# A change to a kernel

A Trainium2 kernel in raw Bass. Each change is traced through the code before it is run; then its result is given, and at the end why.

## The inputs

From the reference program:

~~~python
D_MODEL = 1024
BATCH = 1
SEQ = 512
DEPTH = 2
DEC_BATCH = 8
DEC_SEQ = 8
PAST_LEN = 2048
PAGE_SIZE = 128
D_MIX = D_MODEL
HEAD_DIM = 64
D_ATTN = D_MIX // 2
N_HEADS_A = D_ATTN // HEAD_DIM
ROPE_THETA = 500000.0
IDX_HEADS = 8
IDX_DIM = 64
TOPK_MAX = 256
Q_BLOCK = 128
D_POOL = D_MIX // 4
POOL_WINDOWS = (2, 4, 8, 16)
N_POOL_GROUPS = len(POOL_WINDOWS)
POOL_GROUP_DIM = D_POOL // N_POOL_GROUPS
POOL_STATE = max(POOL_WINDOWS) - 1
D_SGU = D_MIX - D_ATTN - D_POOL
SGU_HEADS = 4
SGU_HEAD_DIM = D_SGU // SGU_HEADS
CHUNK = 128
EPS = 1e-6
NEG_INF = -1e30
IN_SPLIT = (D_ATTN, D_ATTN, D_ATTN, IDX_HEADS * IDX_DIM, IDX_DIM, IDX_HEADS, D_ATTN,
            D_POOL, D_POOL, D_SGU, D_SGU, D_SGU)
IN_OFFSETS = tuple(int(o) for o in np.cumsum(IN_SPLIT)[:-1])
D_IN = int(sum(IN_SPLIT))
kernel_name = 'hybrid_dsa_pool_sgu_decode_step'
_drawn_inputs = setup_inputs
def setup_inputs(seed: int = 0) -> dict:
    key = jax.random.key(seed)
    ks = jax.random.split(key, 16)
    f32 = jnp.float32
    n_pages = PAST_LEN // PAGE_SIZE
    n_used = DEC_BATCH * n_pages
    n_pool = (n_used * 5) // 4
    page_table = jax.random.permutation(ks[0], n_pool)[:n_used].reshape(DEC_BATCH, n_pages).astype(jnp.int32)
    nrm = lambda k, s: jax.random.normal(k, s, f32)
    x_prompt = nrm(ks[1], (BATCH, SEQ, D_MODEL))
    x_sample = nrm(ks[2], (DEC_BATCH, DEC_SEQ, D_MODEL))
    cache_k = nrm(ks[3], (DEPTH, n_pool, PAGE_SIZE, N_HEADS_A, HEAD_DIM))
    cache_v = nrm(ks[4], (DEPTH, n_pool, PAGE_SIZE, N_HEADS_A, HEAD_DIM))
    cache_kidx = nrm(ks[5], (DEPTH, n_pool, PAGE_SIZE, IDX_DIM))
    state_pool = nrm(ks[6], (DEPTH, DEC_BATCH, POOL_STATE, D_POOL))
    norm_pre = 1.0 + 0.05 * nrm(ks[7], (DEPTH, D_MODEL))
    w_in = nrm(ks[8], (DEPTH, D_MODEL, D_IN)) * D_MODEL ** -0.5
    pool_w = nrm(ks[9], (DEPTH, N_POOL_GROUPS, POOL_GROUP_DIM, POOL_GROUP_DIM)) * POOL_GROUP_DIM ** -0.5
    pool_scale = 1.0 + 0.1 * nrm(ks[10], (DEPTH, D_POOL))
    sgu_w = nrm(ks[11], (DEPTH, SGU_HEADS, CHUNK, CHUNK)) * CHUNK ** -0.5
    sgu_b = 1.0 + 0.05 * nrm(ks[12], (DEPTH, SGU_HEADS, CHUNK))
    sgu_norm = 1.0 + 0.05 * nrm(ks[13], (DEPTH, D_SGU))
    w_out = nrm(ks[14], (DEPTH, D_MIX, D_MODEL)) * D_MIX ** -0.5
    norm_post = 1.0 + 0.05 * nrm(ks[15], (DEPTH, D_MODEL))
    return {'x_prompt': x_prompt, 'x_sample': x_sample, 'cache_k': cache_k, 'cache_v': cache_v,
            'cache_kidx': cache_kidx, 'state_pool': state_pool, 'page_table': page_table,
            'norm_pre': norm_pre, 'w_in': w_in, 'pool_w': pool_w, 'pool_scale': pool_scale,
            'sgu_w': sgu_w, 'sgu_b': sgu_b, 'sgu_norm': sgu_norm, 'w_out': w_out, 'norm_post': norm_post}
def setup_inputs(seed=0):
    import zlib
    import numpy as np
    out = dict(_drawn_inputs(seed))
    spreads = {}
    factors = {}
    for name, (base, spread) in spreads.items():
        noise = np.random.default_rng([zlib.crc32(name.encode()), seed]).standard_normal(out[name].shape)
        drawn = base * np.exp(spread * noise) if base else spread * noise
        out[name] = __import__('jax').numpy.asarray(drawn.astype(out[name].dtype))
    for name, factor in factors.items():
        out[name] = (out[name] * factor).astype(out[name].dtype)
    return out
~~~

## The kernel

This version passes the check below. Parts that the changes do not touch are left out, as marked.

~~~python
from contextlib import ExitStack
import numpy as np
import concourse.bass as bass
from concourse import mybir
F32 = mybir.dt.float32
I32 = mybir.dt.int32
BF16 = mybir.dt.bfloat16
ALU = mybir.AluOpType
ACT = mybir.ActivationFunctionType
AX_X = mybir.AxisListType.X
D = 1024
DEPTH = 2
SEQ = 512
NB, TQ = 8, 8
PAST = 2048
PAGE = 128
NPG = PAST // PAGE
H, HD = 8, 64
DA = H * HD
DP = 256
# ... lines 21 to 23 left out
EPS = 1e-6
BIG = 1e30
P = 128
NS = NB * TQ
NROW = SEQ + NS
PT_TILES = SEQ // P
ST = PT_TILES
# ... lines 31 to 36 left out
NCH = NPG // 4
BITS = 31
HK = PAST // 2
HKN = HK + NS
# ... lines 41 to 48 left out
def _pack():
    parts = []
    def add(name, a):
        a = np.asarray(a, np.float32)
        a = a.reshape(a.shape[0], -1)
        full = np.zeros((P, a.shape[1]), np.float32)
# ... lines 55 to 61 left out
    for rt in range(PT_TILES):
# ... lines 63 to 93 left out
    sp, sh, sr, sq = pr // 32, (pr // 16) % 2, (pr // TQ) % 2, pr % TQ
# ... lines 95 to 117 left out
SP_KEYS = (((2, 0), (2, 2), (3, 0), (3, 2), (2, 1), (2, 3), (3, 1)), ((2, 0), (3, 0), (2, 2), (3, 2), (2, 1), (3, 1), (2, 3), (3, 3)))
POOL_KEYS = (((0, 0), (0, 2), (1, 0), (0, 1), (0, 3), (1, 1)), ((0, 0), (0, 2), (0, 1), (0, 3)))
ACT_KEYS = (((1, 2), (3, 3), (1, 3)), ((1, 0), (1, 2), (1, 1), (1, 3)))
# ... lines 121 to 134 stand in the diff
    tiles[3 + l:3 + l] = [("z", l, "qi", ST)]
    tiles += [("z", l, "qi", 0), ("z", l, "qi", 1), ("z", l, "q", ST), ("z", l, "qi", 2), ("z", l, "qi", 3)]
    tiles += [("z", l, "q", rt) for rt in range(PT_TILES)]
# ... lines 138 to 141 left out
    at = {t[2:]: n for n, t in enumerate(tiles)}
    n_out = len(tiles)
    tiles += [("out", l, rt, j) for rt, j in OUTS[l]]
    slots = [([], [], [], [], []) for _ in tiles]
    FRONT, ROWS_A, COLS, ROWS_B, BACK = range(5)
    def put(n, part, *steps, layer=l):
# ... lines 148 to 158 stand in the diff
        put(0, FRONT, ("norm", 3))
        put(1, FRONT, ("xT", ST))
        put(2, FRONT, ("xT", 3))
        for n, s in enumerate(KEY_STEPS[1][4:]):
            put(n, BACK, s)
    put(at["kg", ST] + 2, FRONT, ("kis",), ("whx",))
    put(at["qi", ST] + 1, FRONT, ("qis",))
    for (name, rt), n in at.items():
        if name in ("kg", "qi", "q", "k"):
            put(n, FRONT, ("rope", "ki" if name == "kg" else name, rt))
    put(at["kg", ST], FRONT, ("wexp",))
    put(at["q", ST], FRONT, ("sgus",))
    for rt in range(PT_TILES):
        put(at["qi", rt] + 1 + (rt >= 2), FRONT, ("T", "qi", rt))
# ... lines 173 to 179 stand in the diff
    for name in ("q", "k"):
        for rt in range(PT_TILES):
            put(at[name, rt] + 2, FRONT, ("T", name, rt))
    put(14, BACK, ("silu", "ys"))
# ... lines 184 to 191 left out
    for rt in RTP:
# ... lines 193 to 195 left out
        put(n, ROWS_A if n in LOGITS_FIRST else ROWS_B, ("L", i, c))
# ... lines 197 to 199 left out
    for kind, p in PAGE_SEQ:
        for j in range(NCH):
            n = places.pop(0)
            put(n, COLS, (kind, p, j))
# ... lines 204 to 215 stand in the diff
        put(n2, part2, *[("mk", p, j) for j in range(3, NCH + 1)], ("mx", p))
        put(n3, ROWS_B, ("exp", p))
    pairs = [(i, c) for i in range(1, PT_TILES) for c in range(NC4)]
    for (n, part), (i, c) in zip(PI_PLACES, pairs):
        put(n, part, ("pi", i, c))
# ... lines 221 to 224 left out
    for i, n, a, b in ((1, 20, 0, 6), (1, 21, 6, 12), (1, 22, 12, 16), (2, 22, 0, 3), (2, 23, 3, 11), (2, 24, 11, 16),
                       (3, 24, 0, 2), (3, 25, 2, 6), (3, 26, 6, 10), (3, 27, 10, 14), (3, 28, 14, 16)):
        put(n, BACK, ("psel", i, a, b))
    put(29, BACK, ("pmask",))
    for rt in RTP:
        put(at["uv", rt], BACK, ("ln", rt))
# ... lines 231 to 238 stand in the diff
        put(n + 1, COLS, ("pl", rt))
        put(n + 2, COLS if rt == ST else FRONT, ("py", rt))
        if rt != ST:
            put(n + 3, FRONT, ("yT", rt))
    put(34, BACK, ("silu", "ga"))
    for i, n in enumerate((34, 35, 38, 42)):
# ... lines 245 to 255 stand in the diff
            put(n, FRONT, ("P2", i, c))
    last = {rt: n_out + max(m for m, o in enumerate(OUTS[l]) if o[0] == rt) for rt in RTP}
    for rt in RES[l]:
        if l + 1 == DEPTH and rt == ST:
# ... lines 260 to 273 left out
        for part in parts:
            steps += part
    return steps
STEPS = [s for l in range(DEPTH) for s in _layer(l)]
# ... lines 278 to 285 left out
PAGE_NO = {s: n for n, s in enumerate(PAGES)}
TILES_OF = {}
for _s in STEPS:
    if _s[0] == "z":
        TILES_OF.setdefault((_s[1], CHUNK[_s[2]][0]), []).append(_s)
# ... lines 291 to 299 stand in the diff
    if kind == "P2":
        return [("P",) + s[1:] + (1,)]
# ... lines 302 to 305 left out
    kind = s[0]
    if kind in ("qis", "kis", "whx", "sgus", "H", "mk", "yo", "pl", "sg", "py", "gT", "gaS", "yT"):
        return [s]
    if kind in ("xT", "L"):
# ... lines 310 to 315 left out
    bank, before, last, n = {}, {}, {2: None, 3: None, 6: None}, 0
# ... lines 317 to 348 left out
def _weights_in():
    full, count = [], [0, 0]
# ... lines 351 to 363 left out
def build(nc, x_prompt, x_sample, k_pages_t, v_pages_n, kidx_t, state_pool, page_order, norm_pre_t, w_in, pool_w,
# ... lines 365 to 368 left out
    with ExitStack() as ctx:
        def sb(name, cols, dt=F32):
            return ctx.enter_context(nc.sbuf_tensor(name, [P, cols], dt))
        def sem(name):
            return ctx.enter_context(nc.semaphore(name))
        bank = [ctx.enter_context(nc.psum_tensor(f"bank{i}", [P, 512], F32)) for i in range(8)]
        act_banks, pvp_banks, acc_bank = bank[0:2], bank[4:6], bank[7]
# ... lines 376 to 378 left out
        SCP = {1: r1[:, 0:256], 2: r1[:, 256:640], 3: r1[:, 4640:5152]}
        KIP = r1[:, 640:1152]
        MSK = r1[:, 2048:2592].bitcast(BF16)
        SC = r1[:, 2592:2592 + HKN]
# ... lines 383 to 396 left out
        r2 = sb("r2", NC4 * SEQ)
# ... lines 398 to 405 left out
        ZA = za[:, :].rearrange("p (t d) -> p t d", t=5)
        ZB = zb[:, :].rearrange("p (t d) -> p t d", t=5)
        RPI = [za[:, i * 512:(i + 1) * 512] for i in range(4)]
# ... lines 409 to 411 left out
        SHN = [sh[:, i * NKEY:i * NKEY + NS] for i in range(2)]
        SHC = [sh[:, i * NKEY + NS:(i + 1) * NKEY] for i in range(2)]
# ... lines 414 to 426 left out
        YS = gr[:, 4096:5376].rearrange("p (t d) -> p t d", t=5)
        small = sb("small", 1088)
        QIS = small[:, 0:256].rearrange("p (a n) -> p a n", a=PAIRS)
        WHX = small[:, 256:512].rearrange("p (e a n) -> p e a n", e=2, a=PAIRS)
        KINT = small[:, 512:576]
        KNT = small[:, 576:832].rearrange("p (c n) -> p c n", c=NC4)
# ... lines 433 to 438 left out
        repb = sb("repb", 2 * P, BF16)
# ... lines 440 to 449 left out
        NEWMASK, LATER, QUERY = const("newmask"), const("later"), const("query", NS)
# ... lines 451 to 453 left out
        table = sb("table", NB * NPG, I32)
        wt = sb("wt", 4 * P)
# ... lines 456 to 471 left out
        SS, VAR, RSTD = stats[:, 0:16], stats[:, 16:32], stats[:, 32:48]
        bn = sb("bn", 6 + 10)
        BN6, MV = bn[:, 0:6], bn[:, 6:16].rearrange("p (t e) -> p t e", t=5)
        NB_, SM, MXP = sb("nb", 32), sb("sm", 32), sb("mxp", 32)
# ... lines 476 to 483 left out
        const_in, small_in, table_in = sem("const_in"), sem("small_in"), sem("table_in")
        gpre_in, gpost_in, ident_in = sem("gpre_in"), sem("gpost_in"), sem("identity_in")
        x_in = [sem(f"x_in{i}") for i in range(5)]
        x_back = [sem(f"x_back{i}") for i in range(5)]
        w_in_s = [sem("w_slot0_in"), sem("w_slot1_in")]
        w_first_in, root_ready, o_squared = sem("first_w_in"), sem("root_ready"), sem("out_squares_done")
# ... lines 490 to 495 stand in the diff
        ln_var, ln_root = sem("gating_var_ready"), sem("gating_sqrt_done")
        ovar_ready, ostd_in = sem("out_var_ready"), sem("out_sqrt_done")
        roped = sem("roped")
        ki_doubled = sem("indexer_keys_doubled")
        qi2_ready, wexp_ready, wt_ready = sem("qi2_ready"), sem("wexp_ready"), sem("gating_weights_ready")
        pi_full, pi_free = sem("prompt_score_banks_full"), sem("prompt_score_banks_emptied")
        s_full, s_free, s_free1 = sem("score_banks_full"), sem("score_banks_emptied"), sem("odd_score_banks_emptied")
        rs_free = sem("relu_used")
        madd_ready, pmask_ready = sem("mask_ready"), sem("prompt_mask_ready")
        group_used = sem("page_group_used")
        smax_ready, exp_done = sem("sample_max_ready"), sem("sample_exp_done")
        out_full, od_ready = sem("sample_out_full"), sem("own_heads_ready")
        vn_ready, y_ready = sem("vn_ready"), sem("gating_branch_ready")
        silu_done = sem("silu_done")
        nb_ready, p_ready, pv_done = sem("prompt_max_ready"), sem("prompt_exp_done"), sem("prompt_pv_done")
        gs_ready = sem("head_gates_ready")
        rep_ready = sem("mask_rows_ready")
# ... lines 513 to 518 stand in the diff
            return NO[s] + 1
        def act_filled(*u):
            return ACT_FULL[u]
        def act_emptied(*u):
            return ACT_NO[u] + 1
# ... lines 524 to 532 left out
        def load_keys(eng, kind, l, pair, j, arrived, halves=(0, 1)):
# ... lines 534 to 542 left out
        def keys_free(eng, l, pair):
# ... lines 544 to 546 left out
                eng.wait_ge(dve_free, max(dve_emptied("gT", l - 1, 3), dve_emptied("yT", l - 1, ST), dve_emptied("gaS", l - 1)))
            else:
                eng.wait_ge(act_full, max(act_filled("turn", l - 1, 3, j) for j in range(NCH + 1)))
# ... lines 550 to 556 stand in the diff
            load_rows(0)
            d0 = 0
# ... lines 559 to 564 stand in the diff
            for pair, j in SP_KEYS[0]:
                load_keys(sp, mybir.EngineType.SP, 0, pair, j, sp_keys_in)
            def page_nos(q, n):
                return nc.values_load_multi_w_load_instructions(
                    table[0:1, bass.ds(q, n)], engines=(mybir.EngineType.SP,), min_val=0, max_val=n_pool - 1,
                    skip_runtime_bounds_check_because="page_table names pages of the pool")[1]
            def load_groups(cache, l, nos, used):
                for gi in (0, 2):
                    if used is not None:
                        sp.wait_ge(group_used, used + gi)
# ... lines 575 to 577 left out
            for l in range(DEPTH):
# ... lines 579 to 582 left out
                for n, (phase, pair) in enumerate(PAGE_SEQ):
                    cache = k_pages_t if phase == "K" else v_pages_n
                    first = (l * len(PAGE_SEQ) + n) * NCH
                    if n == 0:
                        sp.wait_ge(s_full, done("S", l, 0, PAIRS - 1))
# ... lines 588 to 591 left out
            for rt in RES[-1]:
                sp.wait_ge(x_new, done("res", DEPTH - 1, rt))
                sp.dma_start(x_rows(y_prompt, y_sample, rt), X[rt][0:rows(rt), :]).then_inc(st_y, 16)
            sp.wait_ge(st_y, 16 * 5)
        @block.gpsimd
        def _(pool):
            n_id = CONST["query"][0] + CONST["query"][1]
            def load_w(n, g):
                l, i = divmod(n, NW)
                behind = _weight_loads(n)
                if behind[g] is not None:
                    pool.wait_ge(act_full, act_filled(*behind[g]))
# ... lines 604 to 627 left out
            def load_small(l):
# ... lines 629 to 633 left out
                pool.dma_start(stt_[0:NB * NSTATE, :], state_pool[l].rearrange("b s d -> (b s) d")).then_inc(small_in, 16)
                pool.dma_start(pscale[:, :], pool_scale[l:l + 1, :].partition_broadcast(P)).then_inc(small_in, 16)
                pool.dma_start(gsgu[:, :], sgu_norm[l:l + 1, :].partition_broadcast(P)).then_inc(small_in, 16)
                pool.dma_start(pool_sample[l, :, 0:NSTATE - TQ, :], state_pool[l, :, TQ:NSTATE, :]).then_inc(st_state, 16)
# ... lines 638 to 641 left out
            pool.dma_start(cst[:, n_id:], consts[:, n_id:]).then_inc(const_in, 16)
            pool.dma_start(bits[:, :], bit_table).then_inc(const_in, 16)
            pool.dma_start(r2[:, 0:2 * P], selectors).then_inc(const_in, 16)
            pool.wait_ge(table_in, 16)
# ... lines 646 to 649 left out
            for s in STEPS:
# ... lines 651 to 669 left out
                elif kind == "z" and s[2] == "v":
                    rt = s[3]
                    pool.wait_ge(act_free, act_emptied(*s))
# ... lines 673 to 675 left out
                elif kind == "z" and s[2:] == ("xg", PT_TILES - 1):
                    pool.wait_ge(act_free, act_emptied(*s))
                    pool.dma_start(pool_prompt[l, 0, :, :], ZA[P - NSTATE:P, PT_TILES - 1, 0:DP]).then_inc(st_xb, 16)
                elif kind == "yT" and s[2] == ST:
# ... lines 680 to 686 stand in the diff
                elif kind == "xl":
                    rt = s[2]
                    if rt in (0, 1):
                        pool.wait_ge(dve_free, dve_emptied("L", l, 2, NC4 - 1, 1))
                        pool.wait_ge(rs_free, done("pi", l, 3, NC4 - 1))
                    else:
                        pool.wait_ge(smax_ready, done("mx", l, PAIRS - 1))
                        pool.wait_ge(act_full, act_filled("P", l, 3, NC4 - 1, 1))
# ... lines 695 to 706 left out
                elif kind == "ldsmall" and l + 1 < DEPTH:
                    pool.wait_ge(dve_free, max(dve_emptied("py", l, ST), dve_emptied("sg", l, ST)))
# ... lines 709 to 711 left out
                    if j == 0:
                        keys_free(pool, l, pair)
                    load_keys(pool, mybir.EngineType.Pool, l, pair, j, pool_keys_in)
# ... lines 715 to 721 stand in the diff
                pool.wait_ge(st_x[i], 16)
        @block.scalar
        def _(act):
            def full(*u):
                act.wait_ge(act_full, act_filled(*u))
                return act_banks[ACT_NO[u] % 2]
            def copy_z(l, name, rt):
                m = rows(rt)
                if name == "kg":
                    if rt == (ST if l == 0 else 0) and l > 0:
                        act.wait_ge(st_cv, 16 * l)
# ... lines 733 to 739 stand in the diff
                elif name == "k":
                    if rt == RTO[0]:
                        act.wait_ge(st_ki, 16 * 5 * (l + 1))
# ... lines 743 to 755 left out
                if name == "kg":
                    if rt == ST:
# ... lines 758 to 760 left out
                        ins = copy(YS[0:m, rt, 92:DP], b[NS:2 * NS, 0:164], ACT.Copy)
                    else:
                        copy(ZB[0:m, rt, 0:HD], b[0:m, 0:HD], ACT.Copy)
                        copy(WI[0:m, rt, :], b[0:m, HD:HD + H], ACT.Copy, scale=float(H) ** -0.5)
                        ins = copy(YS[0:m, rt, :], b[0:m, 72:328], ACT.Copy)
                else:
                    dst = {"qi": ZA, "q": ZA, "k": ZB, "v": V, "uv": ZB, "ga": GA, "xg": ZA}[name]
                    if rt == ST:
                        copy(dst[0:m, rt, 0:256], b[0:NS, 0:256], ACT.Copy)
                        ins = copy(dst[0:m, rt, 256:512], b[NS:2 * NS, 0:256], ACT.Copy)
                    else:
# ... lines 772 to 778 stand in the diff
                            part = slice(t * HD, (t + 1) * HD)
                            dst = QBX[part].rearrange("p (e k) b n -> p e k b n", k=2)
                            src = b[part, 0:256].rearrange("p (e k b q) -> p e k b q", e=2, k=2, b=NB)
                            e0 = (2 * k + t) * TQ
                            ins = nc.scalar.activation(dst[:, :, k, :, e0:e0 + TQ], src[:, :, k, :, :], ACT.Copy)
                elif rt == ST:
                    ins = nc.scalar.activation(KNT, b[:, 0:256].rearrange("p (c n) -> p c n", c=NC4), ACT.Copy)
# ... lines 786 to 792 stand in the diff
                    act.wait_ge(x_in[rt], 16)
                else:
# ... lines 795 to 801 stand in the diff
                nc.scalar.activation(RSTD[0:m, rt:rt + 1], VAR[0:m, rt:rt + 1], ACT.Sqrt).then_inc(rstd_in, 1)
            def copy_turned_weights(l, p, j):
                n = NO["turn", l, p, j]
                b = full("turn", l, p, j)
# ... lines 806 to 812 left out
                nc.scalar.activation(RS[n % 2][:, 0:w], b[:, 0:w], ACT.Copy).then_inc(act_free, 1)
            def out(l, rt, j):
# ... lines 815 to 826 left out
                if rt == ST:
                    nc.scalar.activation(o[:, 0:256], b[0:NS, 0:256], ACT.Copy)
                    nc.scalar.activation(o[:, 256:512], b[NS:2 * NS, 0:256], ACT.Copy).then_inc(act_free, 1)
                else:
                    nc.scalar.activation(o, b[:, :], ACT.Copy).then_inc(act_free, 1)
                act.wait_ge(act_free, act_emptied("out", l, rt, j))
# ... lines 833 to 835 left out
            for s in STEPS:
# ... lines 837 to 839 left out
                elif kind == "keys":
                    pair, j, u = s[2:]
                    if NO[s] == 0:
                        act.wait_ge(table_in, 16)
# ... lines 844 to 850 left out
                elif kind == "kip":
# ... lines 852 to 855 left out
                    nc.scalar.activation(KIP, b[:, :], ACT.Copy).then_inc(act_free, 1)
                elif kind == "S":
# ... lines 858 to 864 left out
                    nc.scalar.activation((RSX if j < 2 else RSN)[2 * p][:, 0:w], bank[4 + 2 * (p % 2)][:, 0:w], ACT.Relu).then_inc(s_free, 1)
                elif kind == "silu":
                    if s[2] == "ga":
                        act.wait_ge(act_free, max(act_emptied("z", l, "ga", rt) for rt in RTP))
# ... lines 869 to 878 left out
                elif kind == "pi":
# ... lines 880 to 885 left out
                    for t in range(2):
                        ins = nc.scalar.activation(RPI[2 * (n % 2) + t][:, 0:w], pvp_banks[t][:, 0:w], ACT.Relu)
# ... lines 888 to 907 left out
                elif kind == "lnr":
                    act.wait_ge(ln_var, l + 1)
                    for rt in RTO:
                        m = rows(rt)
                        ins = nc.scalar.activation(RSTD[0:m, 5 + rt:6 + rt], VAR[0:m, 5 + rt:6 + rt], ACT.Sqrt)
                    ins.then_inc(ln_root, 1)
                elif kind == "E":
# ... lines 915 to 918 left out
                    for t in range(2):
                        z, n = SP_[2 * (m % 2) + t][:, 0:w], i * H + 2 * c + t
                        ins = nc.scalar.activation(z, z, ACT.Exp, bias=NB_[:, n:n + 1], scale=HD ** -0.5,
# ... lines 922 to 949 left out
        def _(dve):
# ... lines 951 to 955 left out
            def also(ins):
                steps[0] += 1
                ins.then_inc(step, 1)
            def full(*u):
                dve.wait_ge(dve_full, dve_filled(*u))
                return bank[DVE_BANK[u]]
# ... lines 962 to 1035 left out
            def mask_piece(l, p, j):
                dve.wait_ge(act_free, act_emptied("K", l, p, j) if j < NCH else act_emptied("snew", l, p))
                b = full("mk", l, p, j)
                part = SHC[p % 2][:, j * 512:(j + 1) * 512] if j < NCH else SHN[p % 2]
# ... lines 1040 to 1058 left out
            def norm(l, rt):
# ... lines 1060 to 1097 left out
            def row_stats(l, rt):
# ... lines 1099 to 1102 left out
                ins = nc.vector.tensor_scalar(VAR[0:m, 5 + rt:6 + rt], MV[0:m, rt, 1:2], EPS, None, ALU.add)
# ... lines 1104 to 1115 left out
            def gate(l, rt):
                m = rows(rt)
                b = full("sg", l, rt)
                if rt == ST:
                    for h in range(4):
                        u = ZB[0:m, rt, h * HD:(h + 1) * HD]
                        ins = nc.vector.scalar_tensor_tensor(u, b[0:m, h * HD:(h + 1) * HD], sbt[0:m, 4 + h:5 + h], u, ALU.add, ALU.mult)
                    own, y = ZB[0:m, rt, 0:DP], YS[0:m, rt, :]
                else:
                    for e in range(2):
# ... lines 1126 to 1128 left out
                        ins = nc.vector.scalar_tensor_tensor(u, z, sbt[:, h:h + 1], u, ALU.add, ALU.mult)
                    own, y = (a[:, 0:PT_TILES, rt * P:(rt + 1) * P] for a in (ZB, YS))
                ins.then_inc(dve_free, 1)
                dve.wait_ge(dve_free, dve_emptied("sg", l, rt))
                dve.wait_ge(silu_done, done("silu", l, "ys"))
                nc.vector.tensor_tensor(y, y, own, ALU.mult).then_inc(y_ready, 1)
            def scale_pool(l, rt):
# ... lines 1136 to 1139 left out
                nc.vector.tensor_tensor(YP[0:m, rt, :], YP[0:m, rt, :], b[0:m, 0:DP], ALU.mult).then_inc(dve_free, 1)
# ... lines 1141 to 1158 left out
            def scale_out(l, rt, j):
                dve.wait_ge(act_free, act_emptied("out", l, rt, j))
# ... lines 1161 to 1170 left out
            for s in STEPS:
# ... lines 1172 to 1188 left out
                elif kind == "whx":
                    b = full(*s)
                    for t in range(2):
                        part = slice(t * HD, (t + 1) * HD)
                        src = b[part, 0:NS].rearrange("p (a e q) -> p e a q", a=PAIRS, e=2)
                        for par in range(2):
                            c0 = t * 16 + par * TQ
                            ins = nc.vector.tensor_copy(WHX[part, par, :, c0:c0 + TQ], src[:, par, :, :])
# ... lines 1197 to 1202 stand in the diff
                            QIS[part].rearrange("p a (h q) -> p h a q", h=H),
# ... lines 1204 to 1212 stand in the diff
                    b = full(*s)
                    nc.vector.tensor_tensor(WS[0:NS].rearrange("p h (b t) -> p h b t", b=NB),
                                            b[0:NS, 0:32].rearrange("p (h t) -> p h t", h=4).unsqueeze(2).to_broadcast([NS, 4, NB, TQ]),
                                            BLOCK.rearrange("p (b t) -> p b t", b=NB).unsqueeze(1).to_broadcast([NS, 4, NB, TQ]), ALU.mult)
                    nc.vector.tensor_copy(sbt[0:NS, 4:8], b[0:NS, 32:36]).then_inc(dve_free, 1)
                elif kind == "S":
                    j, p = s[2:]
                    w = 512 if j < 2 else NS
                    if j == 0 and p == 0 and l > 0:
                        dve.wait_ge(out_full, l * PAIRS)
                        dve.wait_ge(act_full, act_filled("out", l - 1, *OUTS[l - 1][-1]))
# ... lines 1224 to 1226 left out
                    nc.vector.tensor_scalar((RSX if j < 2 else RSN)[2 * p + 1][:, 0:w], bank[5 + 2 * (p % 2)][:, 0:w], 0.0, None, ALU.max)\
                        .then_inc(s_free1, 1)
                elif kind == "H":
# ... lines 1230 to 1234 left out
                    if j < 2:
                        ins = nc.vector.tensor_copy(SC[:, j * 512:(j + 1) * 512], b[:, :])
                    else:
                        ins = nc.vector.tensor_tensor(SC[:, HK:HKN], b[:, 0:NS], NEWMASK, ALU.add)
                    ins.then_inc(dve_free, 1)
# ... lines 1240 to 1257 left out
                elif kind == "pi":
# ... lines 1259 to 1262 left out
                    for t in range(2):
                        wcol = WI[:, i, 2 * c + t:2 * c + t + 1]
                        z = RPI[2 * (n % 2) + t][:, 0:w]
                        if c == 0 and t == 0:
                            ins = nc.vector.tensor_scalar(SCP[i], z, wcol, None, ALU.mult)
                        else:
                            ins = nc.vector.scalar_tensor_tensor(SCP[i], z, wcol, SCP[i], ALU.mult, ALU.add)
                        if t == 0 or c == NC4 - 1:
                            then(ins)
                        else:
                            ins.then_inc(rs_free, 1)
# ... lines 1274 to 1290 left out
                elif kind == "gT":
# ... lines 1292 to 1296 left out
                    ins = nc.vector.tensor_tensor(y, y, pvp_banks[i % 2][:, :].rearrange("p (c n) -> p c n", c=NC4), ALU.mult)
# ... lines 1298 to 1320 left out
                elif kind == "gaS":
                    b = full(*s)
                    dve.wait_ge(dve_free, dve_emptied("yo", l, PAIRS - 1))
# ... lines 1324 to 1329 left out
        def _(pe):
            def act_bank(*u):
                n = ACT_NO[u]
                if n >= 2:
                    pe.wait_ge(act_free, n - 1)
                return act_banks[n % 2]
            last_s = {}
# ... lines 1337 to 1339 left out
            def dve_bank(*u):
# ... lines 1341 to 1343 left out
                if DVE_BANK[u] == 6:
                    pe.wait_ge(s_free, last_s[DVE_SCORED[u]])
                    pe.wait_ge(s_free1, last_s[DVE_SCORED[u]])
# ... lines 1347 to 1356 left out
            def project_tile(l, name, rt):
# ... lines 1358 to 1363 left out
                pe.wait_ge(dve_free, dve_emptied("xT", l, rt, 1))
# ... lines 1365 to 1370 left out
                mm.then_inc(act_full, 1)
            def k_step(l, p, j):
                s = PAGE_NO["K", l, p, j]
                bk = act_bank("K", l, p, j)
                for u in range(2):
# ... lines 1376 to 1380 left out
                    for k in range(2):
                        for par in range(2):
# ... lines 1383 to 1386 left out
                                               tile_position=(0, r0), skip_group_check=True)
                            if k == 1:
# ... lines 1389 to 1395 stand in the diff
                            r0 = par * NS + e * 32
                            mm = pe.matmul(bk[r0:r0 + 32, 0:NS], QBX[:, 2 * e + k, 2 * p + par, :],
                                           KNT[:, 2 * e + k, :], start=(k == 0), stop=(k == 1),
                                           tile_position=(0, r0), skip_group_check=True)
                mm.then_inc(act_full, 1)
            def v_step(l, p, j):
                n = NO["turn", l, p, j]
                pe.wait_ge(act_free, act_emptied("turn", l, p, j))
# ... lines 1404 to 1423 left out
                else:
                    pe.wait_ge(act_free, act_emptied("z", l, "v", ST))
# ... lines 1426 to 1432 left out
            def turn(l, p, j):
# ... lines 1434 to 1442 left out
                t.then_inc(act_full, 1)
            def scores(l, j, p):
# ... lines 1445 to 1457 left out
                if n >= 2:
                    pe.wait_ge(s_free, n - 1)
                    pe.wait_ge(s_free1, n - 1)
                for par in range(2):
                    part = slice(par * HD, (par + 1) * HD)
# ... lines 1463 to 1468 left out
            def head_sums(l, j):
# ... lines 1470 to 1472 left out
                for par in range(2):
                    for p in range(PAIRS):
                        pe.wait_ge(s_free1 if par else s_free, done("S", l, j, p))
# ... lines 1476 to 1478 left out
            def pooled(l, rt):
                m = rows(rt)
                b = dve_bank("pl", l, rt)
                pe.wait_ge(act_free, act_emptied("z", l, "xg", rt))
# ... lines 1483 to 1505 left out
            def prompt_values(l, i, c):
                m = NO["PV", l, i, c]
                pe.wait_ge(act_free, act_emptied(*_last_turned(l, i, c)))
                if c == 0:
                    pe.wait_ge(act_free, act_emptied("z", l, "v", i))
# ... lines 1511 to 1525 left out
            for s in STEPS:
                kind, l = s[:2]
                if kind == "xT":
                    rt = s[2]
                    m = rows(rt)
                    pe.wait_ge(xn_ready, done("norm", l, rt))
                    for kh in range(2):
                        b = dve_bank(*s, kh)
                        for k in range(4):
                            c = (kh * 4 + k) * P
                            t = pe.transpose(b[:, k * P:k * P + m], XN[NO["norm", l, rt] % 2][0:m, c:c + P], IDENT[0:m, 0:m])
                        t.then_inc(dve_full, 1)
                elif kind == "z":
                    project_tile(*s[1:])
                elif kind == "T":
# ... lines 1541 to 1551 stand in the diff
                    for rt in range(PT_TILES):
                        t = pe.transpose(b[:, rt * P:(rt + 1) * P], ZB[:, rt, 128:256], IDENT)
                    t.then_inc(act_full, 1)
# ... lines 1555 to 1568 left out
                elif kind == "sgus":
                    b = dve_bank(*s)
                    pe.wait_ge(const_in, 48)
# ... lines 1572 to 1581 left out
                elif kind == "pi":
                    i, c = s[2:]
                    w = (i + 1) * P
# ... lines 1585 to 1591 stand in the diff
                        part = slice(t * HD, (t + 1) * HD)
                        mm = pe.matmul(pvp_banks[t][:, 0:w], QIT[part, c, i * P:(i + 1) * P], KIP[part, 0:w], start=True, stop=True)
# ... lines 1594 to 1600 stand in the diff
                elif kind == "mk":
                    p, j = s[2:]
                    b = dve_bank(*s)
# ... lines 1604 to 1618 left out
                        mm = pe.matmul(b[:, c * 32:(c + 1) * 32], OD[p % 2][:, c * P:(c + 1) * P], TARGET, start=True, stop=True)
                    mm.then_inc(dve_full, 1)
                elif kind == "L":
# ... lines 1622 to 1628 stand in the diff
                        pe.matmul(b[:, 0:w], QT[part, c, i * P:(i + 1) * P], KT[part, c, 0:w], start=True, stop=True).then_inc(dve_full, 1)
                elif kind == "P":
                    i, c = s[2:]
# ... lines 1632 to 1638 left out
                    tr.then_inc(act_full, 1)
                elif kind == "P2":
# ... lines 1641 to 1645 left out
                    tr.then_inc(act_full, 1)
# ... lines 1647 to 1661 left out
                elif kind == "sg":
# ... lines 1663 to 1673 left out
                    else:
                        pe.wait_ge(vn_ready, max(done("vn", l, t) for t in range(PT_TILES)))
# ... lines 1676 to 1747 left out
        args.append(nc.dram_tensor(name, a.shape, _mybir.dt.from_np(a.dtype), kind="ExternalInput").ap())
# ... lines 1749 to 1754 left out
~~~

## The check

Each version is built for the chip and then run in the instruction-level simulator with its race detector on. The run must end, and the outputs must be finite and agree with the reference within bounds. A version can fail by a data race, a semaphore race, a deadlock, NaN or inf, wrong values, a read of memory that it has not written, or a refusal by the build. The simulator fills memory that was never written with NaN and refuses most reads of bytes that still belong to an earlier tile.

## Change 1, to the kernel above

~~~diff
--- before.py
+++ after.py
@@ -121,14 +121,14 @@
 KEY_STEPS = [[("keys", pair, j, u) for pair, j in ACT_KEYS[l] for u in range(2)] for l in range(DEPTH)]
 def keys_asked(queue, l, odd):
     return sum(8 for n in range(l + 1) for _, j in queue[n] if j % 2 == odd)
-LOGITS_FIRST = (25, 26, 28, 32, 34, 35, 36, 39)
+LOGITS_FIRST = (25, 26, 27, 28, 32, 34, 35, 36, 39)
 TURNS_AT = ((20, 0, 0, (0,)), (20, 4, 0, (1,)), (21, 4, 0, (2,)), (22, 4, 0, (3,)), (23, 0, 0, (4,)),
             (27, 4, 1, (0,)), (29, 4, 1, (1,)), (30, 4, 1, (2,)), (31, 4, 1, (4, 3)),
             (36, 4, 2, (0,)), (37, 4, 2, (1,)), (38, 0, 2, (2,)), (39, 4, 2, (4, 3)),
             (40, 4, 3, (0,)), (41, 4, 3, (1,)), (42, 4, 3, (2,)), (43, 4, 3, (4, 3)))
-MASKS_AT = ((0, (18, 4), (19, 0), 19), (1, (20, 0), (20, 4), 21), (2, (29, 4), (30, 0), 30), (3, (36, 4), (37, 0), 37))
+MASKS_AT = ((0, (18, 4), (19, 0), 19), (1, (20, 0), (20, 4), 21), (2, (29, 4), (30, 0), 30), (3, (36, 0), (37, 0), 37))
 PLACES = [10, 11, 12, 13, 14, 16, 17, 18, 20, 21, 22, 23, 24, 25, 26, 27, 28, 30, 31, 32] + list(range(33, 45))
-PI_PLACES = [(n, part) for n in (18, 19, 20, 21, 22) for part in (1, 3)] + [(23, 1), (24, 3)]
+PI_PLACES = [(18, 1), (18, 3), (19, 1)] + [(n, part) for n in (20, 21, 22, 23) for part in (1, 3)] + [(24, 3)]
 def _layer(l):
     tiles = [("z", l, "kg", rt) for rt in range(PT_TILES)]
     tiles[3 * l:3 * l] = [("z", l, "kg", ST)]
@@ -148,11 +148,10 @@
         slots[n][part].extend((s[0], layer) + s[1:] for s in steps)
     pre = []
     if l == 0:
-        pre = [("norm", 0, ST), ("norm", 0, 0), ("xT", 0, ST), ("xT", 0, 0)]
-        put(0, FRONT, ("norm", 1), ("norm", 2))
-        put(1, FRONT, ("xT", 1), ("norm", 3))
-        put(2, FRONT, ("xT", 2))
-        put(3, FRONT, ("xT", 3))
+        pre = [("norm", 0, ST), ("norm", 0, 0), ("xT", 0, ST), ("xT", 0, 0), ("norm", 0, 1), ("norm", 0, 2)]
+        put(0, FRONT, ("xT", 1), ("norm", 3))
+        put(1, FRONT, ("xT", 2))
+        put(2, FRONT, ("xT", 3))
         for n, s in zip((1, 2, 2, 3, 3, 4), KEY_STEPS[0]):
             put(n, BACK, s)
     else:
@@ -173,7 +172,7 @@
     s0 = 6
     put(s0, BACK, *[("S", j, p) for j in (0, 2) for p in range(PAIRS)], ("H", 0), ("H", 2), *[("S", 1, p) for p in range(PAIRS)])
     put(at["kg", 3] + 2, FRONT, ("kip",))
-    put(s0 - 1, FRONT, ("wt",))
+    put(s0 + 1, FRONT, ("wt",))
     put(s0 + 1, COLS, ("H", 1))
     put(at["q", ST] + 1, FRONT, ("T", "q", ST))
     put(at["k", ST] + 2, ROWS_A, ("T", "k", ST))
@@ -204,12 +203,13 @@
             if kind == "V":
                 if j == NCH - 1:
                     put(n, COLS, ("V", p, NCH), ("od", p))
-                    put(n + 1 + (p < 2), FRONT, ("yo", p))
+                    put(n + 1 + (p == 1), FRONT, ("yo", p))
             elif j == NCH - 1 and p >= 2:
                 put(n, COLS, ("snew", p))
-    put(17, COLS, ("snew", 0), ("snew", 1))
+    put(17, COLS, ("snew", 0))
+    put(18, COLS, ("snew", 1))
     for n, part, p, js in TURNS_AT:
-        if (n, part) != (38, FRONT):
+        if (n, part) not in ((20, FRONT), (38, FRONT)):
             put(n, part, *[("turn", p, j) for j in js])
     for p, (n, part), (n2, part2), n3 in MASKS_AT:
         put(n, part, *[("mk", p, j) for j in range(3)])
@@ -231,8 +231,7 @@
     put(30, FRONT, ("lnr",))
     put(30, BACK, ("vn", 0), ("vn", 1))
     put(31, BACK, ("vn", 2), ("vn", 3), ("vn", ST))
-    put(32, FRONT, ("sg", 0))
-    put(34, FRONT, ("sg", 1))
+    put(34, FRONT, ("sg", 0), ("sg", 1))
     put(37, COLS, ("sg", ST))
     for rt in RTP:
         n = at["xg", rt]
@@ -245,11 +244,11 @@
         put(n, BACK, ("gs", i))
     for i, n in enumerate((35, 38, 42, 44)):
         put(n, FRONT, ("gT", i))
-    put(38, BACK, ("xl", 0), ("xl", 1), ("gpost",))
+    put(40, BACK, ("xl", 0), ("xl", 1), ("gpost",))
     put(44, BACK, ("xl", 2), ("xl", ST), ("xl", 3), ("ldsmall",))
     put(45, ROWS_A, ("yT", ST), ("gaS",))
     for n, part, p, js in TURNS_AT:
-        if (n, part) == (38, FRONT):
+        if (n, part) in ((20, FRONT), (38, FRONT)):
             put(n, part, *[("turn", p, j) for j in js])
     for (i, c), n in zip(HPAIRS, heads[1:] + [42]):
         if i >= 2:
@@ -291,9 +290,10 @@
     elif _s[0] == "out":
         TILES_OF.setdefault((_s[1], len(CHUNKS) + _s[3]), []).append(_s)
 CHUNK_OF = {t: n for n, ts in TILES_OF.items() for t in ts}
+EARLY_T = {s: n for n, s in enumerate(s for s in STEPS if s[0] == "T" and (s[2] != "k" or s[3] == ST))}
 def _act_uses(s):
     kind, l = s[:2]
-    if kind in ("z", "T", "kip", "K", "snew", "turn", "out"):
+    if kind in ("z", "kip", "K", "snew", "turn", "out") or kind == "T" and s not in EARLY_T:
         return [s]
     if kind == "P":
         return [s + (0,)]
@@ -490,6 +490,7 @@
         sp_keys_in, pool_keys_in, act_keys_in = ([sem(f"{q}_{h}_indexer_keys_in") for h in ("even", "odd")] for q in ("sp", "pool", "act"))
         group_in = [sem(f"page_group{i}_in") for i in range(4)]
         act_full, act_free = sem("act_bank_full"), sem("act_bank_emptied")
+        t_full, t_free = sem("turn_bank_full"), sem("turn_bank_emptied")
         dve_full, dve_free = sem("dve_bank_full"), sem("dve_bank_emptied")
         init_done, pw_zeroed = sem("init_done"), sem("pool_w_zeroed")
         sq_done, var_ready, rstd_in, xn_ready = (sem(n) for n in ("squares_done", "var_ready", "sqrt_done", "xn_ready"))
@@ -513,6 +514,7 @@
         x_new = sem("x_new")
         step = sem("vector_step")
         st_k, st_v, st_ki, st_xb, st_cv = (sem(n) for n in ("k_stored", "v_stored", "ki_stored", "xb_stored", "cv_stored"))
+        st_xs = sem("sample_xb_stored")
         st_state, st_y = sem("state_stored"), sem("y_stored")
         st_x = [sem(f"x{i}_stored") for i in range(5)]
         def done(*s):
@@ -550,7 +552,6 @@
                 eng.wait_ge(dve_full, dve_filled("yo", l - 1, 3))
         @block.sync
         def _(sp):
-            sp.dma_start(table[0:1, :], page_order).then_inc(table_in, 16)
             def load_rows(rt):
                 sp.dma_start(X[rt][0:rows(rt), :], x_rows(x_prompt, x_sample, rt)).then_inc(x_in[rt], 16)
             load_rows(ST)
@@ -559,6 +560,7 @@
             for c0, w in CHUNKS[0][1]:
                 sp.dma_start(W[0][:, :, d0:d0 + w], w_in[0][:, c0:c0 + w].rearrange("(k p) n -> p k n", p=P)).then_inc(w_first_in, 16)
                 d0 += w
+            sp.dma_start(table[0:1, :], page_order).then_inc(table_in, 16)
             for rt in range(1, PT_TILES):
                 load_rows(rt)
             sp.wait_ge(table_in, 16)
@@ -680,7 +682,7 @@
                     pool.wait_ge(act_free, act_emptied("z", l, "xg", ST))
                     for b in range(NB):
                         pool.dma_start(pool_sample[l, b, NSTATE - TQ:NSTATE, :],
-                                       ZA[b * TQ:(b + 1) * TQ, ST, 0:DP]).then_inc(st_xb, 16)
+                                       ZA[b * TQ:(b + 1) * TQ, ST, 0:DP]).then_inc(st_xs, 16)
                 elif kind == "sg" and s[2] == ST:
                     pool.wait_ge(vn_ready, done("vn", l, ST))
                     pool.dma_start(chunkv_sample[l].rearrange("b t d -> (b t) d"), ZB[0:NS, ST, DP:2 * DP]).then_inc(st_cv, 16)
@@ -715,7 +717,8 @@
             pool.wait_ge(st_k, 16 * 5 * DEPTH)
             pool.wait_ge(st_v, 16 * 5 * DEPTH)
             pool.wait_ge(st_ki, 16 * 5 * DEPTH)
-            pool.wait_ge(st_xb, 16 * 9 * DEPTH)
+            pool.wait_ge(st_xb, 16 * DEPTH)
+            pool.wait_ge(st_xs, 16 * NB * DEPTH)
             pool.wait_ge(st_state, 16 * DEPTH)
             pool.wait_ge(st_cv, 16 * DEPTH)
             for i in range(5):
@@ -733,7 +736,7 @@
                         act.wait_ge(x_new, done("res", l - 1, RES[l - 1][-1]))
                 elif name == "qi":
                     if rt == ST and l > 0:
-                        act.wait_ge(st_xb, 16 * 9 * l)
+                        act.wait_ge(st_xs, 16 * NB * l)
                 elif name == "q":
                     if rt == ST:
                         act.wait_ge(qi2_ready, l + 1)
@@ -772,7 +775,12 @@
                         ins = copy(dst[0:m, rt, :], b[:, :], ACT.Copy)
                 ins.then_inc(act_free, 1)
             def copy_turned(l, name, rt):
-                b = full("T", l, name, rt)
+                s = ("T", l, name, rt)
+                if s in EARLY_T:
+                    act.wait_ge(t_full, EARLY_T[s] + 1)
+                    b = pvp_banks[EARLY_T[s] % 2]
+                else:
+                    b = full(*s)
                 if name == "q" and rt == ST:
                     for t in range(2):
                         for k in range(2):
@@ -786,7 +794,7 @@
                 else:
                     dst = {"qi": QIT, "q": QT, "k": KT}[name]
                     ins = nc.scalar.activation(dst[:, :, rt * P:(rt + 1) * P], b[:, :].rearrange("p (c n) -> p c n", c=NC4), ACT.Copy)
-                ins.then_inc(act_free, 1)
+                ins.then_inc(t_free if s in EARLY_T else act_free, 1)
             def norm(l, rt):
                 m = rows(rt)
                 if l == 0:
@@ -795,7 +803,7 @@
                     act.wait_ge(x_new, done("res", l - 1, rt))
                     act.dma_start(x_mid[rt * P:rt * P + m, :], X[rt][0:m, :]).then_inc(st_x[rt], 16)
                     act.wait_ge(dve_full, dve_filled("pl", l - 1, 3))
-                    act.wait_ge(st_xb, 16 * 9 * l)
+                    act.wait_ge(st_xb, 16 * l)
                     act.wait_ge(o_squared, sum(s[0] == "out" for s in STEPS[:STEPS.index(("norm", l, rt))]))
                 nc.scalar.activation(JUNK[0:m, :], X[rt][0:m, :], ACT.Square, accum_out=SS[0:m, rt:rt + 1]).then_inc(sq_done, 1)
                 act.wait_ge(var_ready, done("norm", l, rt))
@@ -1197,6 +1205,9 @@
                     ins.then_inc(dve_free, 1)
                 elif kind == "qis":
                     b = full(*s)
+                    if l == 0:
+                        dve.wait_ge(const_in, 48)
+                        also(nc.vector.tensor_copy(repb[:, :], r2[:, 0:2 * P]))
                     for t in range(2):
                         part = slice(t * HD, (t + 1) * HD)
                         ins = nc.vector.tensor_copy(
@@ -1204,9 +1215,6 @@
                             b[part, :].rearrange("p (h a t q) -> p h a t q", h=H, a=PAIRS, t=2)[:, :, :, t, :])
                     ins.then_inc(dve_free, 1)
                 elif kind == "wt":
-                    if l == 0:
-                        dve.wait_ge(const_in, 48)
-                        also(nc.vector.tensor_copy(repb[:, :], r2[:, 0:2 * P]))
                     dve.wait_ge(small_in, 16 * 7 * (l + 1))
                     nc.vector.tensor_tensor(WT, WT, UPPER.unsqueeze(1).to_broadcast([P, 4, P]), ALU.mult).then_inc(wt_ready, 1)
                 elif kind == "sgus":
@@ -1389,7 +1397,7 @@
                                 mm.then_inc(group_used, 1)
             def new_keys(l, p):
                 bk = act_bank("snew", l, p)
-                pe.wait_ge(act_free, act_emptied("T", l, "k", ST))
+                pe.wait_ge(t_free, EARLY_T["T", l, "k", ST] + 1)
                 for k in range(2):
                     for par in range(2):
                         for e in range(2):
@@ -1541,11 +1549,18 @@
                     name, rt = s[2:]
                     z = {"qi": ZA, "q": ZA, "k": ZB}[name]
                     m = rows(rt)
-                    b = act_bank(*s)
+                    if s in EARLY_T:
+                        b = pvp_banks[EARLY_T[s] % 2]
+                        pe.wait_ge(s_free, last_s[l])
+                        pe.wait_ge(s_free1, last_s[l])
+                        if EARLY_T[s] >= 2:
+                            pe.wait_ge(t_free, EARLY_T[s] - 1)
+                    else:
+                        b = act_bank(*s)
                     pe.wait_ge(roped, done("rope", l, name, rt))
                     for c in range(NC4):
                         t = pe.transpose(b[:, c * m:(c + 1) * m], z[0:m, rt, c * P:(c + 1) * P], IDENT[0:m, 0:m])
-                    t.then_inc(act_full, 1)
+                    t.then_inc(t_full if s in EARLY_T else act_full, 1)
                 elif kind == "kip":
                     b = act_bank(*s)
                     pe.wait_ge(ki_doubled, max(KI_NO[l, r] for r in range(PT_TILES)) + 1)
@@ -1585,7 +1600,8 @@
                     if NO[s] % 12 == 0:
                         pe.wait_ge(s_free, last_s[l])
                         pe.wait_ge(s_free1, last_s[l])
-                        pe.wait_ge(act_free, max([act_emptied("kip", l)] + [act_emptied("T", l, "qi", r) for r in range(PT_TILES)]))
+                        pe.wait_ge(act_free, act_emptied("kip", l))
+                        pe.wait_ge(t_free, EARLY_T["T", l, "k", ST] + 1)
                     if NO[s] > 0:
                         pe.wait_ge(pi_free, NO[s])
                     for t in range(2):
@@ -1594,7 +1610,7 @@
                     mm.then_inc(pi_full, 1)
                 elif kind == "K":
                     if s[2:] == (0, 0):
-                        pe.wait_ge(act_free, act_emptied("T", l, "q", ST))
+                        pe.wait_ge(t_free, EARLY_T["T", l, "q", ST] + 1)
                     k_step(*s[1:])
                 elif kind == "snew":
                     new_keys(*s[1:])
@@ -1622,7 +1638,8 @@
                     i, c = s[2:]
                     w = (i + 1) * P
                     if c == 0:
-                        pe.wait_ge(act_free, max(act_emptied("T", l, "q", i), act_emptied("T", l, "k", i)))
+                        pe.wait_ge(t_free, EARLY_T["T", l, "q", i] + 1)
+                        pe.wait_ge(act_free, act_emptied("T", l, "k", i))
                     for t in range(2):
                         part = slice(t * HD, (t + 1) * HD)
                         b = dve_bank(*s, t)
~~~

### Trace

**1. The hunks, in order.**
- `LOGITS_FIRST` gains 27. `MASKS_AT` pair 3 starts at (36, 0) instead of (36, 4). `PI_PLACES` is redrawn.
- Layer 0 start: `norm 1` and `norm 2` move into `pre`, and `xT` 1, 2 and 3 each move one slot earlier.
- `wt` goes from slot 5 to 7, `yo` 0 moves one slot earlier, `snew 1` goes to 18, the turn at (20, FRONT) goes to the second loop, `sg 0` goes to 34, and the first `xl` go to 40.
- `EARLY_T`: transposes of qi, q and the sample k leave banks 0/1 (`act_full`/`act_free`) for `pvp_banks` (banks 4/5) under new `t_full`/`t_free`.
- `st_xs` is split from `st_xb`. The `page_order` load moves after the weight loads.
- The `repb` copy moves from `wt` to `qis`. Waits in `new_keys`, `pi`, `K` and `L` are re-pointed.

**2. Tile numbers.** For l=0 the inserts give kgST, kg0, kg1, qiST, kg2, kg3. For l=1 they give kg0, kg1, kg2, kgST, qiST, kg3. Then come qi0=6, qi1=7, qST=8, qi2=9, qi3=10, q0..q3=11..14. The next tile lines are left out. `snew 0` at (17, COLS) needs T k ST at `at["k", ST] + 2`, so kST=15 fits. Eight groups of five tiles then give `n_out`=40.

**3. Numbering of EARLY_T.** Per layer: qi0 at slot 7, qi1 at 8, qST at 9, qi2 at 11, qi3 at 12, q0..q3 at 13..16, kST at 17 ROWS_A. That is ten, with kST last, so indices are 0..9 and 10..19. The k tiles 0..3 keep `act_full`, as `_act_uses` states. PE and ScalarE both walk `STEPS`, so the increments of `t_full` (PE only) and `t_free` (ScalarE only) come in index order.

**4. First trips and a middle trip.** Index 0: PE writes bank 4 after `s_free` and `s_free1` reach `last_s[l]`. ScalarE waits `t_full` >= 1, reads bank 4, and raises `t_free` to 1. Index 1 uses bank 5. Index 2 waits `t_free` >= 1, so bank 4 is empty. Index 9 waits `t_free` >= 8, meaning index 7 is emptied. Index 10 waits 9 and takes bank 4, last filled by index 8. The two-slot rule holds.

**5. Who else uses banks 4 and 5?** `S` does: ScalarE reads `bank[4 + 2 * (p % 2)]`, VectorE reads bank 5 or 7. All S steps are at (6, BACK) and the first early T is at 7. The two score waits cover both readers, so PE does not write during a score read. The Trainium skill calls simultaneous access to one bank and quadrant a collision, so this wait is essential. It is present.

**6. Could `pi` overwrite an uncopied T?** `pi` starts at (18, ROWS_A) and writes both banks. Its first trip waits `pe.wait_ge(t_free, EARLY_T["T", l, "k", ST] + 1)`, value 10 or 20, which covers every early copy including QIT. `kip` keeps its `act_free` wait. For layer 1, any layer-0 reader of banks 4/5 must be cleared before layer-1 S writes them. Those S waits are left out, and the early T follows S in any case.

**7. Is any consumer still waiting in the old numbering?** `K` waits for qST on `t_free`; `snew` for kST; `L` for q i on `t_free` and k i on `act_free`. `act_emptied("T", l, "k", i)` still exists for i<4. A stale lookup in a printed line would be an unknown key; none remains.

**8. ZA reuse.** ScalarE writes q into ZA after T qi read it. z q0 is tile 11 and T qi0 is at 7; z q2 is tile 13 and T qi2 is at 11. The fill wait for z comes from a later PE matmul, and the Trainium skill states that matmuls complete in program order. `RPI` lies on `za[:, 0:2048]`. The first pi write follows T q3 at 16 by the same order. Closed.

**9. `PI_PLACES`.** The count is 3+8+1=12 for 3×4 pairs. i=1 ends at (20, 1) and its `psel` is at (20, BACK). i=2 ends at (22, 1) and its `psel` is at (22, BACK). i=3 ends at (24, 3) and its `psel` is at (24, BACK). The last slot is still 24, so the boundary with later users of banks 4/5 does not move.

**10. Layer 0 norms.** The order is norm ST, norm 0, xT ST, xT 0, norm 1, norm 2, xT 1, norm 3. `XN[NO % 2]`: norm 1 reuses buffer 0 after xT ST, norm 2 reuses buffer 1 after xT 0, norm 3 follows xT 1. The relative order of these steps is as before. ScalarE now waits for x rows 1 and 2 before copying kgST; SP issues those loads without waiting on ScalarE, so no cycle.

**11. Table load.** SP issues it after the weights and before its own `sp.wait_ge(table_in, 16)`. The pool and ScalarE waits remain. No printed line makes the preceding SP loads depend on them.

**12. `repb`.** `qis` is at 4 in layer 0, and the copy waits `const_in` 48, fed by three unconditional pool loads. `wt` at 7 loses its own wait, but VectorE is strict FIFO and `qis` precedes it. Does anything overwrite r2 earlier? The copy runs earlier than at slot 5, so a later overwriter only gains margin. `sgus` at 8 still follows `wt` at 7.

**13. `st_xb` and `st_xs`.** Prompt stores total 16 per layer, sample stores 8×16=128. The norm waits 16·l, qi ST waits 128·l, and the tail waits 16·DEPTH and 128·DEPTH. ZA ST is rewritten by the qi ST copy, which carries the new wait. Does the norm write the sample tile earlier, through `JUNK` or `XN`? Their definitions are left out. If either covered za columns 2048 and up, the sample store would race. No printed line shows that.

**14. Pages and masks.** PLACES puts K0 at 10–13, K1 at 14,16,17,18, V0 at 20–23, K2 at 24–27, V1 at 28,30–32, K3 at 33–36, V2 at 37–40. This order is inferred from `TURNS_AT`. mk 3 pieces 0..2 at (36, 0) need K3 at 33, 34, 35; piece 3 at (37, 0) needs 36. `snew 1` at 18 precedes mk 1 piece 4 at (20, 4). The slot-20 turn now follows mk 1 pieces 0..2, which need K1 at 14, 16, 17 only. No cycle.

**15. Remaining moves.** V0 and `od` 0 are at (23, COLS) and `yo` 0 at (24, FRONT), so production precedes use. The destination of `yo` is left out. `sg` 0 and 1 at 34 follow `vn` at 31 and precede yT at xg+3 (38 or later). `xl` at (40, BACK) precedes the end of any out tile group from 41 on, and its printed waits concern L, pi, mx and P only. L at 27 moves within its slot; its P placement is left out, and neighbouring slots 25, 26 and 28 are already first.

**16. Weighing.** No printed step yields a fault. The riskiest new access is the early transpose into banks 4/5, closed by the `s_free`/`s_free1` waits, the `t_free` two-slot wait and the wait in front of `pi`. Residual doubt lies in the left-out aliases of `JUNK`/`XN` and of `yo`; a fault there would be a data race. The forecast is a pass.

Verdict before the run: it passes the check (chance of passing: 79 in 100).

### Result

The version passed the check. It also gave the right result on a Trainium2 chip.

## Why change 1 passed

A near version failed with a data race:

~~~text
RaceCondition: Single-core race (core 0)
READ(r2) without proper synchronization with prior op WRITE(r2) which is Activation instruction #68, but this READ is only synchronized with Activation instructions through #67.
Prior Instruction I-6031 : ACT Activation wait:S[turn_bank_full]>=1 out=[dt.float32@r2_set:[[2048, 128], [512, 4], [1, 128]]] in=[dt.float32@bank4_set:[[512, 128], [1, 512]], 0, 1, 0] func=ActivationFunctionType.Copy  update:S[turn_bank_emptied]++1
Current Instruction I-7543 : DVE TensorCopy wait:S[const_in]>=48 out=[dt.bfloat16@repb_set:[[256, 128], [1, 256]]] in=[dt.float32@r2_set:[[2048, 128], [1, 256]]]  update:S[vector_step]++1
~~~

From that version to this one:

~~~diff
--- before.py
+++ after.py
@@ -1206,4 +1206,7 @@
                 elif kind == "qis":
                     b = full(*s)
+                    if l == 0:
+                        dve.wait_ge(const_in, 48)
+                        also(nc.vector.tensor_copy(repb[:, :], r2[:, 0:2 * P]))
                     for t in range(2):
                         part = slice(t * HD, (t + 1) * HD)
@@ -1213,7 +1216,4 @@
                     ins.then_inc(dve_free, 1)
                 elif kind == "wt":
-                    if l == 0:
-                        dve.wait_ge(const_in, 48)
-                        also(nc.vector.tensor_copy(repb[:, :], r2[:, 0:2 * P]))
                     dve.wait_ge(small_in, 16 * 7 * (l + 1))
                     nc.vector.tensor_tensor(WT, WT, UPPER.unsqueeze(1).to_broadcast([P, 4, P]), ALU.mult).then_inc(wt_ready, 1)
~~~

The weakest place is the read of `r2` by `nc.vector.tensor_copy(repb[:, :], r2[:, 0:2 * P])`. The near message shows that the first early transpose's copy (`turn_bank_full` >= 1, from `bank4`) writes `r2`, with rows of 512 and four blocks of 128; that fits `QIT` for qi 0, whose definition is left out.

In the near version the copy sat in `wt`, at slot 7, where T qi 0 also stands. PE's gate, `pe.wait_ge(s_free1, last_s[l])`, covers VectorE only through S at (6, BACK). Nothing made the ScalarE write wait for a VectorE read after S: the message has the read ordered only through Activation #67, and the write is #68. The selectors could be overwritten before they were read; the effect on a chip is not run.

Here the copy stands in `qis`, slot 4 in layer 0, in front of S. The chain is: copy, later S instructions on VectorE raising `s_free1`, PE's wait, transpose, `t_full`, ScalarE write. The Trainium skill calls VectorE's queue strict FIFO, which makes this gate cover the copy. In the kernel before the change, `wt` was at slot 5, also in front of S and of T qi 0 at 7; the lines that raise `roped`, for which PE's T qi 0 waited there, are left out.

The trace in hindsight. The forecast was right. Step 12 decided it: the copy moved to slot 4, earlier than slot 5. It closed the risk by margin alone and never named T qi 0's write into `r2` or the `s_free1` gate that orders it; step 5 found that gate, but for banks 4 and 5 only. No step's conclusion is false. Step 4's "last filled by index 8" holds among the early transposes only, since `pi` writes `pvp_banks` in between. Steps 2, 10, 14 and 15 rest partly on left-out lines (tile order, slot order, `PAGE_SEQ`, `OUTS`), and step 8 on a fill wait not printed in full. The pass settles, for the simulator's schedule, the doubts about `JUNK`, `XN` and `yo`.

To carry over. When a step is moved past a gate that another engine's write depends on, list every read inside the moved step and check that each buffer's next writer is ordered after that read, for example by a wait on the read itself or, where the read is a compute instruction, on a later compute instruction of the same engine.
